# A change to a kernel

A Trainium2 kernel in Tile. Each change is traced through the code before it is run; then its result is given, and at the end why.

## The inputs

From the reference program:

~~~python
D_MODEL = 1024
BATCH = 1
SEQ = 256
DEPTH = 2
D_FF = 2816
GDN_HEADS = 8
GDN_DK = 128
GDN_DV = 128
GDN_CONV = 4
CHUNK = 64
CNV_CH = 1024
CNV_K = 31
W_Q = GDN_HEADS * GDN_DK
W_K = GDN_HEADS * GDN_DK
W_V = GDN_HEADS * GDN_DV
W_Z = GDN_HEADS * GDN_DV
W_BETA = GDN_HEADS
W_A = GDN_HEADS
W_GLU = 2 * CNV_CH
W_GATE = 2 * D_MODEL
SPLITS = [int(s) for s in np.cumsum([W_Q + W_K + W_V, W_Z, W_BETA, W_A, W_GLU])]
P_IN = W_Q + W_K + W_V + W_Z + W_BETA + W_A + W_GLU + W_GATE
RMS_EPS = 1e-6
LN_EPS = 1e-5
kernel_name = "hybrid_gdn_conformer_macaron_sandwich"
_drawn_inputs = setup_inputs
def setup_inputs(seed: int = 0) -> dict:
    key = jax.random.key(seed)
    ks = iter(jax.random.split(key, 40))
    def nrm(shape, scale):
        return jax.random.normal(next(ks), shape, jnp.float32) * scale
    def gain(shape):
        return 1.0 + 0.02 * jax.random.normal(next(ks), shape, jnp.float32)
    L = DEPTH
    inp = {}
    inp["x"] = nrm((BATCH, SEQ, D_MODEL), 1.0)
    inp["ffn1_norm_pre"] = gain((L, D_MODEL))
    inp["ffn1_norm_post"] = gain((L, D_MODEL))
    inp["ffn1_w_in"] = nrm((L, D_MODEL, 2 * D_FF), D_MODEL ** -0.5)
    inp["ffn1_w_out"] = nrm((L, D_FF, D_MODEL), D_FF ** -0.5)
    inp["mix_norm_pre"] = gain((L, D_MODEL))
    inp["mix_norm_post"] = gain((L, D_MODEL))
    inp["mix_w_in"] = nrm((L, D_MODEL, P_IN), D_MODEL ** -0.5)
    inp["gdn_conv_w"] = nrm((L, GDN_CONV, W_Q + W_K + W_V), GDN_CONV ** -0.5)
    inp["gdn_a_log"] = jnp.log(jax.random.uniform(next(ks), (L, GDN_HEADS), jnp.float32, 1.0, 16.0))
    dt = jnp.exp(jax.random.uniform(next(ks), (L, GDN_HEADS), jnp.float32, np.log(1e-3), np.log(1e-1)))
    inp["gdn_dt_bias"] = dt + jnp.log(-jnp.expm1(-dt))
    inp["gdn_norm_w"] = gain((L, GDN_DV))
    inp["gdn_w_o"] = nrm((L, GDN_HEADS * GDN_DV, D_MODEL), (GDN_HEADS * GDN_DV) ** -0.5)
    inp["cnv_pw1_b"] = nrm((L, W_GLU), 0.02)
    inp["cnv_dw_w"] = nrm((L, CNV_K, CNV_CH), CNV_K ** -0.5)
    inp["cnv_dw_b"] = nrm((L, CNV_CH), 0.02)
    inp["cnv_ln_g"] = gain((L, CNV_CH))
    inp["cnv_ln_b"] = nrm((L, CNV_CH), 0.02)
    inp["cnv_w_o"] = nrm((L, CNV_CH, D_MODEL), CNV_CH ** -0.5)
    inp["cnv_b_o"] = nrm((L, D_MODEL), 0.02)
    inp["mix_w_out"] = nrm((L, D_MODEL, D_MODEL), D_MODEL ** -0.5)
    inp["ffn2_norm_pre"] = gain((L, D_MODEL))
    inp["ffn2_norm_post"] = gain((L, D_MODEL))
    inp["ffn2_w_in"] = nrm((L, D_MODEL, 2 * D_FF), D_MODEL ** -0.5)
    inp["ffn2_w_out"] = nrm((L, D_FF, D_MODEL), D_FF ** -0.5)
    return inp
def setup_inputs(seed=0):
    import zlib
    import numpy as np
    out = dict(_drawn_inputs(seed))
    spreads = {}
    factors = {'ffn1_norm_post': 3.46,
     'mix_norm_post': 2.728,
     'gdn_norm_w': 10.726,
     'cnv_pw1_b': 3.37,
     'cnv_ln_g': 24.252,
     'cnv_ln_b': 23.626,
     'ffn2_norm_pre': 4.155,
     'ffn2_norm_post': 16.931,
     'cnv_b_o': 17.458}
    for name, (base, spread) in spreads.items():
        noise = np.random.default_rng([zlib.crc32(name.encode()), seed]).standard_normal(out[name].shape)
        drawn = base * np.exp(spread * noise) if base else spread * noise
        out[name] = __import__('jax').numpy.asarray(drawn.astype(out[name].dtype))
    for name, factor in factors.items():
        out[name] = (out[name] * factor).astype(out[name].dtype)
    return out
~~~

## The kernel

This version passes the check below. Parts that the changes do not touch are left out, as marked.

~~~python
from contextlib import ExitStack
import numpy as np
import concourse.bass as bass
import concourse.tile as tile
from concourse import mybir
from concourse._compat import with_exitstack
F32 = mybir.dt.float32
F32R = mybir.dt.float32r
I32 = mybir.dt.int32
AF = mybir.ActivationFunctionType
ALU = mybir.AluOpType
P = 128
D = 1024
SEQ = 256
NL = 2
DFF = 2816
H = 8
KW = 31
RING = 8
RMS_EPS = 1e-6
LN_EPS = 1e-5
NEG = -1e30
C_CW, C_DW, C_DB, C_BA, C_BG, C_LG, C_LB, C_NW = 0, 96, 344, 352, 360, 368, 376, 384
N_PCH = 385
R_F1PRE, R_F1POST, R_MPRE, R_MPOST, R_BO, R_F2PRE, R_F2POST = range(7)
K_ID, K_TRI, K_BLK, K_CM0, K_CM1, K_MASK = (128 * i for i in range(6))
class Stream:
    def __init__(self, nc, pool, pieces):
        self.nc, self.pool, self.pieces = nc, pool, pieces
        self.loaded, self.taken = [], 0
        self.nload = 0
        for _ in range(RING):
            self.load()
    def load(self):
        if self.nload >= len(self.pieces):
            return
        nc, src = self.nc, self.pieces[self.nload]
        n = src.shape[-1]
        raw = self.pool.tile([P, D], F32, name="raw", tag="raw", bufs=3)
        hi = self.pool.tile([P, D], F32R, name="whi", tag="whi", bufs=RING)
        lo = self.pool.tile([P, D], F32R, name="wlo", tag="wlo", bufs=RING)
# ... lines 42 to 46 left out
    def peek(self, i):
        return self.loaded[self.taken + i]
    def done(self):
        self.loaded[self.taken] = None
        self.taken += 1
        self.load()
@with_exitstack
def trunk(ctx: ExitStack, tc: tile.TileContext, x_in, consts, feat, pch, tokp,
# ... lines 55 to 57 left out
    cpool = ctx.enter_context(tc.tile_pool(name="const", bufs=1))
    ring = ctx.enter_context(tc.tile_pool(name="ring", bufs=1))
    slots = ctx.enter_context(tc.tile_pool(name="slots", bufs=1))
    work = ctx.enter_context(tc.tile_pool(name="work", bufs=1))
    psum = ctx.enter_context(tc.tile_pool(name="psum", bufs=1, space=bass.MemoryType.PSUM))
    dram = ctx.enter_context(tc.tile_pool(name="dram", bufs=1, space=bass.MemoryType.DRAM))
    def slot(i, shape, dt=F32, name=None):
        return slots.tile(shape, dt, name=name or f"s{i}", tag=f"s{i}")
    def small(n, name, dt=F32, bufs=2):
        return work.tile([P, n], dt, name=name, tag=f"sm_{name}", bufs=bufs)
    def tokt(name="tok", shape=None, dt=F32):
        return work.tile(shape or [P, 512], dt, name=name, tag="tok", bufs=4)
    def stt(name="st", shape=None):
        return work.tile(shape or [P, 256], F32, name=name, tag="st", bufs=4)
    def ps_mm():
        return psum.tile([P, 512], F32, name="mm", tag="mm", bufs=4)
    def ps_tr(shape=None):
        return psum.tile(shape or [P, 4, P], F32, name="tr", tag="tr", bufs=2)
    def ps_gd(shape=None):
        return psum.tile(shape or [P, 4, P], F32, name="gd", tag="gd", bufs=2)
    V, S, T = nc.vector, nc.scalar, nc.tensor
    cst = cpool.tile([P, 6 * P], F32, name="cst")
    nc.gpsimd.dma_start(cst, consts)
    ident = cst[:, K_ID:K_ID + P]
    tri = cst[:, K_TRI:K_TRI + P]
    blk = cst[:, K_BLK:K_BLK + P]
    cmask = [cst[:, K_CM0:K_CM0 + P], cst[:, K_CM1:K_CM1 + P]]
    negmask = cst[:, K_MASK:K_MASK + P]
    def xtile(tb):
        return slots.tile([P, D], F32, name=f"x{tb}", tag=f"x{tb}")
    x = [xtile(tb) for tb in range(2)]
    for tb in range(2):
        nc.sync.dma_start(x[tb], x_in[tb * P:(tb + 1) * P, :])
    pieces = []
    for l in range(depth):
        pieces += [w1i[l, i] for i in range(44)] + [w1o[l, i] for i in range(22)]
        m = [mw[l, i] for i in range(84)]
        pieces += m[:16] + [mkb[l, i] for i in range(4)] + [mkc[l, i] for i in range(2)] + m[16:]
        pieces += [w2i[l, i] for i in range(44)] + [w2o[l, i] for i in range(22)]
    st = Stream(nc, ring, pieces)
    def load_feat(l, r, si):
        t = slot(si, [P, D], name="wbc")
        nc.gpsimd.dma_start(t, feat[l, r:r + 1, :].broadcast_to([P, D]))
        return t
    def rsqrt(o, v, n):
        y = work.tile([P, n], F32, name="nw_y", tag=f"nw_y{n}", bufs=2)
        a = work.tile([P, n], F32, name="nw_a", tag=f"nw_a{n}", bufs=2)
        hv = work.tile([P, n], F32, name="nw_h", tag=f"nw_h{n}", bufs=2)
        V.tensor_scalar(y.bitcast(I32), v.bitcast(I32), 1, None, op0=ALU.logical_shift_right)
        V.tensor_scalar(y.bitcast(I32), y.bitcast(I32), -1, 0x5F3759DF, op0=ALU.mult, op1=ALU.add)
        V.tensor_scalar(hv, v, -0.5, None, op0=ALU.mult)
        for it in range(3):
            dst = o if it == 2 else y
            if n == 1:
                V.scalar_tensor_tensor(a, y, y, hv, op0=ALU.mult, op1=ALU.mult)
            else:
                V.tensor_tensor(a, y, y, op=ALU.mult)
                V.tensor_tensor(a, a, hv, op=ALU.mult)
            V.scalar_tensor_tensor(dst, a, 1.5, y, op0=ALU.add, op1=ALU.mult)
    def split(hi, lo, src):
        S.copy(hi, src)
        V.tensor_tensor(lo, src, hi.bitcast(F32), op=ALU.subtract)
    def pre(tb, wbc, xws):
        xw = slot(xws, [P, D], name="xw")
        hi = slots.tile([P, 8, P], F32R, name="xth", tag=f"xth{tb}")
        lo = slots.tile([P, 8, P], F32R, name="xtl", tag=f"xtl{tb}")
# ... lines 124 to 132 left out
        S.activation(junk, x[tb], AF.Square, accum_out=ss)
# ... lines 134 to 137 left out
    def post(tb, acc, wbc, half, fws, jks):
        fw = slot(fws, [P, D], name="fw")
        jk = slot(jks, [P, D], name="jk")
        ss = small(2, "ss2")
        for hf in range(2):
            cs = slice(hf * 512, hf * 512 + 512)
            S.activation(jk[:, cs], acc[hf], AF.Square, accum_out=ss[:, hf:hf + 1])
            V.scalar_tensor_tensor(fw[:, cs], acc[hf], half, wbc[:, cs], op0=ALU.mult, op1=ALU.mult)
        s1 = small(1, "ss1")
        V.tensor_tensor(s1, ss[:, 0:1], ss[:, 1:2], op=ALU.add)
        V.tensor_scalar(s1, s1, 1.0 / D, RMS_EPS, op0=ALU.mult, op1=ALU.add)
        r = small(1, "rpost")
        rsqrt(r, s1, 1)
        for hf in range(2):
            cs = slice(hf * 512, hf * 512 + 512)
            V.scalar_tensor_tensor(x[tb][:, cs], fw[:, cs], r, x[tb][:, cs], op0=ALU.mult, op1=ALU.add)
    def mm3(o, xh, xl, wh, wl, start, stop):
        T.matmul(o, xh, wh, start=start, stop=False)
        T.matmul(o, xh, wl, start=False, stop=False)
        T.matmul(o, xl, wh, start=False, stop=stop)
    def proj_in(xt, chunks, ev, fin):
        def run(c, tb, ps, drop):
            n, kp = chunks[c]
            for i in range(8 // kp):
                wh, wl = st.peek(0 if drop else run.at + i)
                for k in range(kp):
                    kt = i * kp + k
                    mm3(ps[:, :n], xt[tb][0][:, kt, :], xt[tb][1][:, kt, :],
                        wh[:, k * n:(k + 1) * n], wl[:, k * n:(k + 1) * n], kt == 0, kt == 7)
                if drop:
                    st.done()
        pss = {}
        run.at = 0
        for c in (0, 1):
            pss[c, 0] = ps_mm()
            run(c, 0, pss[c, 0], False)
            run.at += 8 // chunks[c][1]
        for c in (0, 1):
            ev(c, 0, pss[c, 0])
        for c in (0, 1):
            pss[c, 1] = ps_mm()
            run(c, 1, pss[c, 1], True)
            ev(c, 1, pss[c, 1])
            fin(c)
        for c in range(2, len(chunks)):
            n, kp = chunks[c]
            ps = [ps_mm(), ps_mm()]
            for i in range(8 // kp):
                wh, wl = st.peek(0)
                for tb in range(2):
                    for k in range(kp):
                        kt = i * kp + k
                        mm3(ps[tb][:, :n], xt[tb][0][:, kt, :], xt[tb][1][:, kt, :],
                            wh[:, k * n:(k + 1) * n], wl[:, k * n:(k + 1) * n], kt == 0, kt == 7)
                st.done()
            for tb in range(2):
                ev(c, tb, ps[tb])
            fin(c)
    def proj_out(lhs, nkt, ev):
        acc = [[ps_mm(), ps_mm()] for _ in range(2)]
        def go(kt, tb, w):
            ah, al = lhs(kt, tb)
            for hf in range(2):
                cs = slice(hf * 512, hf * 512 + 512)
                mm3(acc[tb][hf], ah, al, w[0][:, cs], w[1][:, cs], kt == 0, kt == nkt - 1)
        tail = nkt - RING
        kt = 0
        while kt < tail:
            b = min(2, tail - kt)
            for tb in range(2):
                for j in range(b):
                    go(kt + j, tb, st.peek(j))
            for j in range(b):
                st.done()
            kt += b
        for j in range(RING):
            go(tail + j, 0, st.peek(j))
        ev(0, acc[0])
        for j in range(RING):
            go(tail + j, 1, st.peek(0))
            st.done()
        ev(1, acc[1])
    def ffn(xt, l, wpost, after):
        act = []
        gated = {}
        def ev(c, tb, ps):
            a = tokt("ag", [P, 2, 256])
            S.activation(a[:, 0, :], ps[:, 0:256], AF.Silu, scale=xt[tb][2])
            V.scalar_tensor_tensor(a[:, 1, :], ps[:, 256:512], xt[tb][2], a[:, 0, :], op0=ALU.mult, op1=ALU.mult)
            if tb == 0:
                gated[c] = ps_tr([P, 2, 2, P])
            for k in range(2):
                T.transpose(gated[c][:, k, tb, :], a[:, 1, k * P:(k + 1) * P], ident)
        def fin(c):
            t = slot(c, [P, 2, 2, 2, P], F32R, name="act")
            split(t[:, 0], t[:, 1], gated.pop(c))
            act.append(t)
        proj_in(xt, [(512, 2)] * 11, ev, fin)
        wbc = load_feat(l, wpost, 17)
        def lhs(kt, tb):
            t = act[kt // 2]
            return t[:, 0, kt % 2, tb, :], t[:, 1, kt % 2, tb, :]
        def done(tb, acc):
            post(tb, acc, wbc, 0.5, 11 + tb, 13 + tb)
            after(tb)
        proj_out(lhs, 22, done)
    def mixer(xt, l, after_mix):
        pc = work.tile([P, N_PCH], F32, name="pc", tag="pc", bufs=1)
        nc.gpsimd.dma_start(pc, pch[l])
        tp = work.tile([P, 2, 16], F32, name="tp", tag="tp", bufs=1)
        nc.gpsimd.dma_start(tp, tokp[l].broadcast_to([P, 2, 16]))
        xs = [dram.tile([P, D], F32, name=f"xs{l}{tb}") for tb in range(2)]
        for tb in range(2):
            nc.gpsimd.dma_start(xs[tb], x[tb])
        rs = [xt[tb][2] for tb in range(2)]
        bgh = small(8, "bgh", bufs=1)
        V.tensor_scalar(bgh, pc[:, C_BG:C_BG + 8], 0.5, None, op0=ALU.mult)
        aexp = small(16, "aexp", bufs=1)
        S.activation(aexp, tp[:, 0, :], AF.Exp)
        def cw(t, j):
            return pc[:, C_CW + 4 * t + j:C_CW + 4 * t + j + 1]
        def dw(t, j):
            return pc[:, C_DW + KW * t + j:C_DW + KW * t + j + 1]
        def pcc(base, t):
            return pc[:, base + t:base + t + 1]
        def to_channels(stage, cols):
            tr = ps_tr([P, len(cols), 2, P])
            for i, c0 in enumerate(cols):
                for tb in range(2):
                    T.transpose(tr[:, i, tb, :], stage[tb][:, c0:c0 + P], ident)
            return tr.rearrange("p i b t -> p i (b t)")
        hT = [slot(0, [P, 4, SEQ], name="hT0"), slot(1, [P, 4, SEQ], name="hT1")]
        def h_of(t):
            return hT[t // 4][:, t % 4, :]
        def fin_glu(c, stage):
            for i in range(2):
                t = 2 * c + i
                tr = to_channels(stage, [i * P, 256 + i * P])
                sg = stt("sg")
                S.activation(sg, tr[:, 1, :], AF.Tanh, scale=0.5, bias=bgh[:, t:t + 1])
                S.activation(sg, sg, AF.Copy, scale=0.5, bias=0.5)
                V.scalar_tensor_tensor(h_of(t), tr[:, 0, :], pcc(C_BA, t), sg, op0=ALU.add, op1=ALU.mult)
        def conv31(t):
            h = h_of(t)
            acc = stt("cacc")
            S.activation(acc[:, 1:SEQ], h[:, 0:SEQ - 1], AF.Identity, scale=dw(t, KW - 2), bias=pcc(C_DB, t))
            S.copy(acc[:, 0:1], pcc(C_DB, t))
            for sh in range(2, KW):
                V.scalar_tensor_tensor(acc[:, sh:], h[:, :SEQ - sh], dw(t, KW - 1 - sh), acc[:, sh:],
                                       op0=ALU.mult, op1=ALU.add)
            V.scalar_tensor_tensor(h, h, dw(t, KW - 1), acc, op0=ALU.mult, op1=ALU.add)
        ba = small(32, "ba", bufs=1).rearrange("p (k g b h) -> p k g b h", k=2, g=2, b=2)
        def conv4(dst, src, t):
            acc = stt("c4")
            S.activation(acc, src, AF.Copy, scale=cw(t, 3))
            for sh in range(1, 4):
                V.scalar_tensor_tensor(acc[:, sh:], src[:, :SEQ - sh], cw(t, 3 - sh), acc[:, sh:],
                                       op0=ALU.mult, op1=ALU.add)
            S.activation(dst, acc, AF.Silu)
# ... lines 297 to 308 left out
        G = small(16, "G", bufs=1)
        DT = [None, None]
        GX = [None, None]
        def decays():
            pre_a = small(16, "pre_a", bufs=1)
            ein = small(32, "ein", bufs=1)
            V.tensor_tensor(pre_a, ba[:, 1].rearrange("p g b h -> p (g b h)"), tp[:, 1, :], op=ALU.add)
            V.tensor_copy(ein[:, 0:16], ba[:, 0].rearrange("p g b h -> p (g b h)"))
            V.scalar_tensor_tensor(ein[:, 16:32], pre_a, -1.0, pre_a, op0=ALU.mult, op1=ALU.max)
            eo = small(32, "eo", bufs=1)
            S.activation(eo, ein, AF.Exp, scale=-1.0)
            b1 = small(16, "b1", bufs=1)
            V.tensor_scalar(b1, eo[:, 0:16], 1.0, None, op0=ALU.add)
            V.reciprocal(beta, b1)
            e = eo[:, 16:32]
            q = small(16, "lq", bufs=1)
            V.tensor_scalar(q, e, 2.0, None, op0=ALU.add)
            V.reciprocal(q, q)
            s_ = small(16, "ls", bufs=1)
            V.tensor_tensor(s_, e, q, op=ALU.mult)
            s2 = small(16, "ls2", bufs=1)
            V.tensor_tensor(s2, s_, s_, op=ALU.mult)
            p = small(16, "lp", bufs=1)
            V.tensor_scalar(p, s2, 1.0 / 17, None, op0=ALU.mult)
            for k in (15, 13, 11, 9, 7, 5, 3):
                V.scalar_tensor_tensor(p, p, 1.0 / k, s2, op0=ALU.add, op1=ALU.mult)
            V.scalar_tensor_tensor(p, p, 1.0, s_, op0=ALU.add, op1=ALU.mult)
            m = small(16, "lm", bufs=1)
            V.tensor_scalar(m, pre_a, 0.0, None, op0=ALU.max)
            V.scalar_tensor_tensor(m, p, 2.0, m, op0=ALU.mult, op1=ALU.add)
            g = small(16, "g", bufs=1)
            V.scalar_tensor_tensor(g, m, -1.0, aexp, op0=ALU.mult, op1=ALU.mult)
            ps = ps_gd([P, 512])
            T.matmul(ps[:, 0:16], tri, g, start=True, stop=True)
            T.matmul(ps[:, 16:32], blk, g, start=True, stop=True)
            T.matmul(ps[:, 32:48], cmask[0], g, start=True, stop=True)
            T.matmul(ps[:, 48:64], cmask[1], g, start=True, stop=True)
            T.matmul(ps[0:16, 128:256], g, tri, start=True, stop=True)
            V.tensor_copy(G, ps[:, 0:16])
            xin = small(64, "xin", bufs=1)
            S.copy(xin, ps[:, 0:64])
            V.tensor_tensor(xin[:, 16:32], xin[:, 16:32], G, op=ALU.subtract)
            S.activation(ex, xin, AF.Exp)
            V.tensor_scalar(neg_eg, ex[:, 0:16], -1.0, None, op0=ALU.mult)
            gr = stt("gr", [P, P])[0:16]
            S.copy(gr, ps[0:16, 128:256])
            gd = dram.tile([16, P], F32, name=f"gd{l}")
            nc.gpsimd.dma_start(gd, gr)
            for gp in range(2):
                gx = slot(6 + gp, [P, 8, P], name="gx")
                row = gd[gp * 8:gp * 8 + 8, :].rearrange("a b -> (a b)").rearrange("(o n) -> o n", o=1)
                nc.gpsimd.dma_start(gx.rearrange("p a b -> p (a b)"), row.broadcast_to([P, D]))
                dt = slot(8 + gp, [P, 8, P], name="dt")
                for th in range(8):
                    V.scalar_tensor_tensor(dt[:, th, :], gx[:, th, :], G[:, gp * 8 + th:gp * 8 + th + 1], negmask,
                                           op0=ALU.subtract, op1=ALU.min)
                S.activation(dt, dt, AF.Exp)
                S.activation(gx, gx, AF.Exp)
                DT[gp], GX[gp] = dt, gx
        def k_head(gp, hl, src):
            conv4(kT[gp][:, hl, :], src, 8 + gp * 4 + hl)
        def k_tokens(gp):
            for tb in range(2):
                tr = ps_tr()
                for hl in range(4):
                    T.transpose(tr[:, hl, :], kT[gp][:, hl, tb * P:(tb + 1) * P], ident)
                S.copy(ktok[gp][:, tb * 4:tb * 4 + 4, :], tr)
                for hl in range(4):
                    th = gp * 8 + tb * 4 + hl
                    jk = stt("jk", [P, P])
                    S.activation(jk, ktok[gp][:, tb * 4 + hl, :], AF.Square, accum_out=ssk[:, th:th + 1])
            c = slice(gp * 8, gp * 8 + 8)
            ve = small(8, "ve")
            V.tensor_scalar(ve, ssk[:, c], 1e-6, None, op0=ALU.add)
            rsqrt(rk[:, c], ve, 8)
            V.tensor_tensor(irk[:, c], ve, rk[:, c], op=ALU.mult)
            V.tensor_tensor(sc[:, c], rk[:, c], rk[:, c], op=ALU.mult)
            V.tensor_tensor(sc[:, c], sc[:, c], beta[:, c], op=ALU.mult)
            V.tensor_tensor(kds[:, c], sc[:, c], ex[:, 16 + gp * 8:24 + gp * 8], op=ALU.mult)
        AT = [None, None]
        U = [None, None]
        dA = [dram.tile([8, 4, 32, 32], F32, name=f"dA{l}{gp}") for gp in range(2)]
        dU = dram.tile([64, 1024], F32, name=f"dU{l}")
        dTn = dram.tile([64, 1024], F32, name=f"dT{l}")
        def similarity(gp):
            at = slot(10 + gp, [P, 8, P], name="at")
            u = slot(12 + gp, [P, 8, P], name="u")
            nc.gpsimd.memset(u, 0.0)
            for tb in range(2):
                ps = ps_gd()
                for hl in range(4):
                    kk = kT[gp][:, hl, tb * P:(tb + 1) * P]
                    T.matmul(ps[:, hl, :], kk, kk, start=True, stop=True)
                for hl in range(4):
                    th = tb * 4 + hl
                    V.scalar_tensor_tensor(at[:, th, :], ps[:, hl, :], sc[:, gp * 8 + th:gp * 8 + th + 1],
                                           DT[gp][:, th, :], op0=ALU.mult, op1=ALU.mult)
            for j in range(4):
                js = slice(32 * j, 32 * j + 32)
                nc.gpsimd.dma_start(dA[gp][:, j].rearrange("t s c -> s t c"), at[js, :, js])
            AT[gp], U[gp] = at, u
        def inverse():
            ia = slot(16, [P, D], name="ia")
            iu = slot(17, [P, D], name="iu")
            for gp in range(2):
                nc.gpsimd.dma_start(ia[gp * 32:gp * 32 + 32, :],
                                    dA[gp].rearrange("t j s c -> (t j) (s c)"))
            V.memset(iu[0:64, :], 0.0)
            V.memset(iu[0:64, 0:1024:33], 1.0)
            a = ia.rearrange("p (s c) -> p s c", s=32)
            u = iu.rearrange("p (s c) -> p s c", s=32)
            for s in range(31):
                n, m = s + 1, 31 - s
                tmp = stt("itmp", [P, 256])[0:64, 0:n * m].rearrange("p (n m) -> p n m", n=n)
                V.tensor_tensor(tmp, u[0:64, 0:n, s:s + 1].broadcast_to([64, n, m]),
                                a[0:64, s:s + 1, s + 1:32].broadcast_to([64, n, m]), op=ALU.mult)
                V.tensor_tensor(u[0:64, 0:n, s + 1:32], u[0:64, 0:n, s + 1:32], tmp, op=ALU.subtract)
            it = slot(16, [P, D], name="it")
            V.tensor_copy(it[0:64, :].rearrange("p (c s) -> p c s", c=32), u[0:64].rearrange("p s c -> p c s"))
            nc.gpsimd.dma_start(dU, iu[0:64, :])
            nc.gpsimd.dma_start(dTn, it[0:64, :])
            du = dU.rearrange("(g t j) (s c) -> g t j s c", g=2, j=4, s=32)
            dt = dTn.rearrange("(g t j) (s c) -> g t j s c", g=2, j=4, s=32)
            for gp in range(2):
                for j in range(4):
                    js = slice(32 * j, 32 * j + 32)
                    nc.gpsimd.dma_start(U[gp][js, :, js], du[gp, :, j].rearrange("t s c -> s t c"))
                tn = stt("tn", [P, 8, 32])
                for j in (0, 2):
                    js = slice(32 * j, 32 * j + 32)
                    nc.gpsimd.dma_start(tn[js], dt[gp, :, j].rearrange("t s c -> s t c"))
                xs_ = stt("xs", [P, 8, 32])
                ps = ps_gd([P, 16, 32])
                for b in (0, 64):
                    for th in range(8):
                        T.matmul(ps[b + 32:b + 64, th, :], AT[gp][b:b + 32, th, b + 32:b + 64], tn[b:b + 32, th, :],
                                 start=True, stop=True)
                for b in (0, 64):
                    S.copy(xs_[b + 32:b + 64], ps[b + 32:b + 64, 0:8, :])
                for b in (0, 64):
                    for th in range(8):
                        T.matmul(ps[b:b + 32, 8 + th, :], xs_[b + 32:b + 64, th, :],
                                 U[gp][b + 32:b + 64, th, b + 32:b + 64], start=True, stop=True)
                for b in (0, 64):
                    S.activation(U[gp][b:b + 32, :, b + 32:b + 64], ps[b:b + 32, 8:16, :], AF.Copy, scale=-1.0)
        vr = [None, None]
        def v_tokens(gp, vT):
            t = slot(14 + gp, [P, 8, P], name="vr")
            for tb in range(2):
                tr = ps_tr()
                for hl in range(4):
                    T.transpose(tr[:, hl, :], vT[:, hl, tb * P:(tb + 1) * P], ident)
                for hl in range(4):
                    th = tb * 4 + hl
                    S.activation(t[:, th, :], tr[:, hl, :], AF.Copy, scale=irk[:, gp * 8 + th:gp * 8 + th + 1])
            vr[gp] = t
        qT = [None, None]
        qkT = [None, None]
        def q_tokens(gp):
            for tb in range(2):
                tr = ps_tr()
                for hl in range(4):
                    T.transpose(tr[:, hl, :], qT[gp][:, hl, tb * P:(tb + 1) * P], ident)
                for hl in range(4):
                    th = gp * 8 + tb * 4 + hl
                    jk = stt("jk", [P, P])
                    S.activation(jk, tr[:, hl, :], AF.Square, accum_out=ssq[:, th:th + 1])
            qk = slot(18 + gp, [P, 8, P], name="qk")
            for tb in range(2):
                ps = ps_gd()
                for hl in range(4):
                    c = slice(tb * P, (tb + 1) * P)
                    T.matmul(ps[:, hl, :], kT[gp][:, hl, c], qT[gp][:, hl, c], start=True, stop=True)
                for hl in range(4):
                    th = tb * 4 + hl
                    V.scalar_tensor_tensor(qk[:, th, :], ps[:, hl, :], sc[:, gp * 8 + th:gp * 8 + th + 1],
                                           DT[gp][:, th, :], op0=ALU.mult, op1=ALU.mult)
            qkT[gp] = qk
            qv = qT[gp].rearrange("p h (b t) -> p b h t", b=2)
            V.tensor_tensor(qv, qv, GX[gp].rearrange("p (b h) t -> p b h t", b=2), op=ALU.mult)
        def q_scale():
            ve = small(16, "vq", bufs=1)
            V.tensor_scalar(ve, ssq, 1e-6, None, op0=ALU.add)
            rsqrt(rq, ve, 16)
            V.tensor_scalar(rq, rq, P ** -0.5, None, op0=ALU.mult)
        wT = [None, None]
        def w_mats(gp):
            ug = slot(10 + gp, [P, 8, P], name="ug")
            for th in range(8):
                S.activation(ug[:, th, :], U[gp][:, th, :], AF.Copy, scale=neg_eg[:, gp * 8 + th:gp * 8 + th + 1])
            w = slot(8 + gp, [P, 8, P], name="wt")
            for tb in range(2):
                ps = ps_gd()
                for hl in range(4):
                    th = tb * 4 + hl
                    T.matmul(ps[:, hl, :], ktok[gp][:, th, :], ug[:, th, :], start=True, stop=True)
                S.copy(w[:, tb * 4:tb * 4 + 4, :], ps)
            for th in range(8):
                S.activation(ktok[gp][:, th, :], ktok[gp][:, th, :], AF.Copy,
                             scale=kds[:, gp * 8 + th:gp * 8 + th + 1])
            wT[gp] = w
        o = [None, None]
        state = [None, None]
        def scan(i):
            tb, hf = i // 2, i % 2
            r = slice(64 * hf, 64 * hf + 64)
            vn = [None, None]
            for gp in range(2):
                ps = ps_gd()
                for hl in range(4):
                    th = tb * 4 + hl
                    T.matmul(ps[r, hl, :], U[gp][r, th, r], vr[gp][r, th, :], start=True, stop=(i == 0))
                    if i:
                        T.matmul(ps[r, hl, :], wT[gp][:, th, r], state[gp][:, hl, :], start=False, stop=True)
                vn[gp] = tokt("vn", [P, 4, P])
                S.copy(vn[gp][r], ps[r])
            for gp in range(2):
                ps = ps_gd()
                for hl in range(4):
                    th = tb * 4 + hl
                    if i:
                        T.matmul(ps[r, hl, :], qT[gp][:, hl, tb * P + 64 * hf:tb * P + 64 * hf + 64],
                                 state[gp][:, hl, :], start=True, stop=False)
                    T.matmul(ps[r, hl, :], qkT[gp][r, th, r], vn[gp][r, hl, :], start=(i == 0), stop=True)
                S.copy(o[gp][r, tb * 4:tb * 4 + 4, :], ps[r])
            if i == 3:
                return
            for gp in range(2):
                ps = ps_gd()
                for hl in range(4):
                    T.matmul(ps[:, hl, :], ktok[gp][r, tb * 4 + hl, :], vn[gp][r, hl, :], start=True, stop=True)
                if i == 0:
                    state[gp] = work.tile([P, 4, P], F32, name="state", tag=f"state{gp}", bufs=1)
                    S.copy(state[gp], ps)
                else:
                    for hl in range(4):
                        c = 32 + hf * 16 + gp * 8 + tb * 4 + hl
                        V.scalar_tensor_tensor(state[gp][:, hl, :], state[gp][:, hl, :], ex[:, c:c + 1], ps[:, hl, :],
                                               op0=ALU.mult, op1=ALU.add)
        z = [None, None]
        gate = {}
        stage = {}
        chunks = [(512, 2)] * 4 + [(272, 2), (256, 4)] + [(512, 2)] * 11
        staged = None
        def ev(c, tb, ps):
            n = chunks[c][0]
            if c < 10:
                t = tokt("stg")
                if c == 4:
                    S.activation(ba[:, :, :, tb, :], ps[:, 0:16].rearrange("p (k g h) -> p k g h", k=2, g=2),
                                 AF.Copy, scale=rs[tb])
                    S.activation(t[:, 0:256], ps[:, 16:272], AF.Copy, scale=rs[tb])
                else:
                    S.activation(t[:, :n], ps[:, :n], AF.Copy, scale=rs[tb])
                stage[c, tb] = t
            elif c < 13:
                gp = c - 11
                if c == 10:
                    t = tokt("stg")
                    S.activation(t, ps, AF.Copy, scale=rs[tb])
                    stage[c, tb] = t
                else:
                    if tb == 0:
                        z[gp] = slot(2 + gp, [P, 8, P], name="z")
                    S.activation(z[gp][:, tb * 4:tb * 4 + 4, :], ps.rearrange("p (h d) -> p h d", h=4), AF.Silu,
                                 scale=rs[tb])
            else:
                k = c - 13
                if tb == 0:
                    gate[k] = slot((6, 7, 10, 11)[k], [P, 2, 512], name="gate")
                S.activation(gate[k][:, tb, :], ps, AF.Tanh, scale=rsh[tb])
        rsh = []
        for tb in range(2):
            t = small(1, f"rsh{tb}")
            V.tensor_scalar(t, rs[tb], 0.5, None, op0=ALU.mult)
            rsh.append(t)
        def heads(gp, n0, n, c0, which):
            for b in range(0, n, 2):
                tr = to_channels(staged, [c0 + (b + i) * P for i in range(2)])
                for i in range(2):
                    which(gp, n0 + b + i, tr[:, i, :])
        def fin(c):
            nonlocal staged
            if c < 11:
                staged = [stage.pop((c, 0)), stage.pop((c, 1))]
            if c < 4:
                fin_glu(c, staged)
                if c:
                    conv31(c - 1)
            elif c == 4:
                decays()
                heads(0, 0, 2, 0, k_head)
            elif c == 5:
                heads(0, 2, 2, 0, k_head)
                k_tokens(0)
                similarity(0)
            elif c == 6:
                heads(1, 0, 4, 0, k_head)
                k_tokens(1)
                similarity(1)
                inverse()
            elif c in (7, 8):
                gp = c - 7
                vT = slot(18 + gp, [P, 4, SEQ], name="vT")
                heads(gp, 0, 4, 0, lambda g, hl, src: conv4(vT[:, hl, :], src, 16 + g * 4 + hl))
                v_tokens(gp, vT)
                conv31(3 + gp)
            elif c in (9, 10):
                gp = c - 9
                qT[gp] = slot(16 + gp, [P, 4, SEQ], name="qT")
                heads(gp, 0, 4, 0, lambda g, hl, src: conv4(qT[g][:, hl, :], src, g * 4 + hl))
                q_tokens(gp)
                w_mats(gp)
                if gp == 1:
                    q_scale()
            elif c == 11:
                o[0] = slots.tile([P, 8, P], F32, name="o0", tag="x0")
                o[1] = slots.tile([P, 8, P], F32, name="o1", tag="x1")
                scan(0)
                conv31(5)
            elif c == 12:
                scan(1)
                conv31(6)
            elif c == 13:
                scan(2)
                conv31(7)
            elif c == 14:
                scan(3)
            if c == 14:
                conv_norm()
            if c == 15:
                o_norm()
        cT = [None, None]
        def conv_norm():
            xh = []
            for tb in range(2):
                stats = small(12, "bns").rearrange("p (a b) -> p a b", a=2)
                trs = []
                for hf in range(2):
                    tr = ps_tr()
                    for k in range(4):
                        T.transpose(tr[:, k, :], hT[hf][:, k, tb * P:(tb + 1) * P], ident)
                    V.bn_stats(stats[:, hf, :], tr.rearrange("p a b -> p (a b)"))
                    trs.append(tr)
# ... lines 653 to 662 left out
            for tb in range(2):
                if tb == 0:
                    hi, lo = slot(0, [P, 8, P], F32R, name="cth"), slot(1, [P, 8, P], F32R, name="ctl")
                else:
                    hi = slots.tile([P, 8, P], F32R, name="cth", tag="xth1")
                    lo = slots.tile([P, 8, P], F32R, name="ctl", tag="xtl1")
# ... lines 669 to 720 left out
        def ev_a(tb, acc):
            hi = slot(16 + tb, [P, 8, P], F32R, name="yth")
            lo = slot(18 + tb, [P, 8, P], F32R, name="ytl")
            for hf in range(2):
                gt = gate[hf][:, tb, :]
# ... lines 726 to 728 left out
                for k in range(4):
                    T.transpose(tr[:, k, :], gt[:, k * P:(k + 1) * P], ident)
                ks = slice(hf * 4, hf * 4 + 4)
                S.activation(hi[:, ks], tr, AF.Copy, scale=0.5)
                V.scalar_tensor_tensor(lo[:, ks], tr, 0.5, hi.bitcast(F32)[:, ks], op0=ALU.mult, op1=ALU.subtract)
            yT[tb] = (hi, lo)
        proj_out(lambda kt, tb: (cT[tb][0][:, kt, :], cT[tb][1][:, kt, :]), 8, ev_b)
        proj_out(lambda kt, tb: (oT[kt // 4][0][:, kt % 4, tb, :], oT[kt // 4][1][:, kt % 4, tb, :]), 8, ev_a)
        for tb in range(2):
            x[tb] = xtile(tb)
            nc.gpsimd.dma_start(x[tb], xs[tb])
        wbc = load_feat(l, R_MPOST, 5)
        def done(tb, acc):
            post(tb, acc, wbc, 1.0, 2 + tb, 8 + tb)
            after_mix(tb)
        proj_out(lambda kt, tb: (yT[tb][0][:, kt, :], yT[tb][1][:, kt, :]), 8, done)
    xt = [None, None]
    def make_pre(l, r, ws, xws):
        hold = {}
        def f(tb):
            if tb == 0:
                hold["w"] = load_feat(l, r, ws)
            xt[tb] = pre(tb, hold["w"], xws + tb)
        return f
    f = make_pre(0, R_F1PRE, 18, 15)
    f(0)
    f(1)
    for l in range(depth):
        ffn(list(xt), l, R_F1POST, make_pre(l, R_MPRE, 18, 15))
        mixer(list(xt), l, make_pre(l, R_F2PRE, 0, 6))
        def last(tb):
            nc.sync.dma_start(out[tb * P:(tb + 1) * P, :], x[tb])
        ffn(list(xt), l, R_F2POST, make_pre(l + 1, R_F1PRE, 18, 15) if l + 1 < depth else last)
def _pieces(w, cols, kp):
    s = w[:, :, cols]
    n_l, k, n = s.shape
    return s.reshape(n_l, k // (P * kp), kp, P, n).transpose(0, 1, 3, 2, 4).reshape(n_l, k // (P * kp), P, kp * n)
def _arrays(inputs, depth=NL):
    a = {k: np.asarray(v)[:depth] if k != "x" else np.asarray(v) for k, v in inputs.items()}
    cat = np.concatenate
    L = depth
    def ffn_in(w):
        return cat([_pieces(w, np.r_[256 * j:256 * j + 256, DFF + 256 * j:DFF + 256 * j + 256], 2)
                    for j in range(11)], axis=1)
    def dense(w):
        return _pieces(w, np.r_[0:D], 1)
    m = a["mix_w_in"]
    o_z, o_b, o_glu, o_g = 3072, 4096, 4112, 6160
    glu = [np.r_[o_glu + 256 * j:o_glu + 256 * j + 256, o_glu + D + 256 * j:o_glu + D + 256 * j + 256]
           for j in range(4)]
    k1 = [np.r_[1536:2048]]
    v = [np.r_[2048:2560], np.r_[2560:3072]]
    q = [np.r_[0:512], np.r_[512:1024]]
    z = [np.r_[o_z:o_z + 512], np.r_[o_z + 512:o_z + 1024]]
    gates = [np.r_[o_g + 512 * j:o_g + 512 * j + 512] for j in range(4)]
    mw = cat([_pieces(m, c, 2) for c in glu + k1 + v + q + z + gates]
             + [dense(a["cnv_w_o"]), dense(a["gdn_w_o"]), dense(a["mix_w_out"])], axis=1)
    mkb = _pieces(m, np.r_[o_b:o_b + 16, 1024:1280], 2)
    mkc = _pieces(m, np.r_[1280:1536], 4)
    def ch(t):
        return t.reshape(L, -1, P).transpose(0, 2, 1)
    pch = cat([
        a["gdn_conv_w"].reshape(L, 4, 24, P).transpose(0, 3, 2, 1).reshape(L, P, 96),
        a["cnv_dw_w"].reshape(L, KW, 8, P).transpose(0, 3, 2, 1).reshape(L, P, 8 * KW),
        ch(a["cnv_dw_b"]), ch(a["cnv_pw1_b"][:, :D]), ch(a["cnv_pw1_b"][:, D:]),
        ch(a["cnv_ln_g"]), ch(a["cnv_ln_b"]), a["gdn_norm_w"].reshape(L, P, 1)], axis=2)
    feat = np.stack([a["ffn1_norm_pre"], a["ffn1_norm_post"], a["mix_norm_pre"], a["mix_norm_post"],
                     a["cnv_b_o"], a["ffn2_norm_pre"], a["ffn2_norm_post"]], axis=1)
    def heads(t):
        return np.tile(t.reshape(L, 2, 1, 4), (1, 1, 2, 1)).reshape(L, 16)
    tokp = np.stack([heads(a["gdn_a_log"]), heads(a["gdn_dt_bias"])], axis=1).reshape(L, 1, 2, 16)
    i = np.arange(P)
    same = (i[:, None] // 64) == (i[None, :] // 64)
    upper = same & (i[:, None] <= i[None, :])
    consts = cat([np.eye(P), upper, same, np.tile((i < 64)[:, None], (1, P)), np.tile((i >= 64)[:, None], (1, P)),
# ... lines 804 to 808 left out
def kernel(**inputs):
# ... lines 810 to 814 left out
    args = [nc.dram_tensor(n, v.shape, mybir.dt.from_np(v.dtype), kind="ExternalInput").ap()
            for n, v in arrays.items()]
    res = nc.dram_tensor("out_0_dram", (SEQ, D), F32, kind="ExternalOutput").ap()
# ... lines 818 to 822 left out
~~~

## The check

Each version is built for the chip and then run in the instruction-level simulator with its race detector on. The run must end, and the outputs must be finite and agree with the reference within bounds. A version can fail by a data race, a semaphore race, a deadlock, NaN or inf, wrong values, a read of memory that it has not written, or a refusal by the build. The simulator fills memory that was never written with NaN and refuses most reads of bytes that still belong to an earlier tile. Tile gives a tile its slot at its first write; tiles of one tag take their slots in the order in which the code first writes them, while other ready work may be reordered; a deadlock over slots is found when the kernel is built.

## Change 1, to the kernel above

~~~diff
--- before.py
+++ after.py
@@ -77,7 +77,7 @@
         return psum.tile(shape or [P, 4, P], F32, name="gd", tag="gd", bufs=2)
     V, S, T = nc.vector, nc.scalar, nc.tensor
     cst = cpool.tile([P, 6 * P], F32, name="cst")
-    nc.gpsimd.dma_start(cst, consts)
+    nc.sync.dma_start(cst, consts)
     ident = cst[:, K_ID:K_ID + P]
     tri = cst[:, K_TRI:K_TRI + P]
     blk = cst[:, K_BLK:K_BLK + P]
@@ -92,12 +92,12 @@
     for l in range(depth):
         pieces += [w1i[l, i] for i in range(44)] + [w1o[l, i] for i in range(22)]
         m = [mw[l, i] for i in range(84)]
-        pieces += m[:16] + [mkb[l, i] for i in range(4)] + [mkc[l, i] for i in range(2)] + m[16:]
+        pieces += m[:4] + [mkb[l, i] for i in range(4)] + [mkc[l, i] for i in range(2)] + m[4:]
         pieces += [w2i[l, i] for i in range(44)] + [w2o[l, i] for i in range(22)]
     st = Stream(nc, ring, pieces)
     def load_feat(l, r, si):
         t = slot(si, [P, D], name="wbc")
-        nc.gpsimd.dma_start(t, feat[l, r:r + 1, :].broadcast_to([P, D]))
+        nc.sync.dma_start(t, feat[l, r:r + 1, :].broadcast_to([P, D]))
         return t
     def rsqrt(o, v, n):
         y = work.tile([P, n], F32, name="nw_y", tag=f"nw_y{n}", bufs=2)
@@ -155,7 +155,7 @@
         T.matmul(o, xh, wh, start=start, stop=False)
         T.matmul(o, xh, wl, start=False, stop=False)
         T.matmul(o, xl, wh, start=False, stop=stop)
-    def proj_in(xt, chunks, ev, fin):
+    def proj_in(xt, chunks, ev, fin, skew=True):
         def run(c, tb, ps, drop):
             n, kp = chunks[c]
             for i in range(8 // kp):
@@ -168,18 +168,19 @@
                     st.done()
         pss = {}
         run.at = 0
-        for c in (0, 1):
-            pss[c, 0] = ps_mm()
-            run(c, 0, pss[c, 0], False)
-            run.at += 8 // chunks[c][1]
-        for c in (0, 1):
-            ev(c, 0, pss[c, 0])
-        for c in (0, 1):
-            pss[c, 1] = ps_mm()
-            run(c, 1, pss[c, 1], True)
-            ev(c, 1, pss[c, 1])
-            fin(c)
-        for c in range(2, len(chunks)):
+        if skew:
+            for c in (0, 1):
+                pss[c, 0] = ps_mm()
+                run(c, 0, pss[c, 0], False)
+                run.at += 8 // chunks[c][1]
+            for c in (0, 1):
+                ev(c, 0, pss[c, 0])
+            for c in (0, 1):
+                pss[c, 1] = ps_mm()
+                run(c, 1, pss[c, 1], True)
+                ev(c, 1, pss[c, 1])
+                fin(c)
+        for c in range(2 if skew else 0, len(chunks)):
             n, kp = chunks[c]
             ps = [ps_mm(), ps_mm()]
             for i in range(8 // kp):
@@ -217,7 +218,7 @@
             go(tail + j, 1, st.peek(0))
             st.done()
         ev(1, acc[1])
-    def ffn(xt, l, wpost, after):
+    def ffn(xt, l, wpost, after, skew=True):
         act = []
         gated = {}
         def ev(c, tb, ps):
@@ -232,7 +233,7 @@
             t = slot(c, [P, 2, 2, 2, P], F32R, name="act")
             split(t[:, 0], t[:, 1], gated.pop(c))
             act.append(t)
-        proj_in(xt, [(512, 2)] * 11, ev, fin)
+        proj_in(xt, [(512, 2)] * 11, ev, fin, skew)
         wbc = load_feat(l, wpost, 17)
         def lhs(kt, tb):
             t = act[kt // 2]
@@ -243,12 +244,12 @@
         proj_out(lhs, 22, done)
     def mixer(xt, l, after_mix):
         pc = work.tile([P, N_PCH], F32, name="pc", tag="pc", bufs=1)
-        nc.gpsimd.dma_start(pc, pch[l])
+        nc.sync.dma_start(pc, pch[l])
         tp = work.tile([P, 2, 16], F32, name="tp", tag="tp", bufs=1)
-        nc.gpsimd.dma_start(tp, tokp[l].broadcast_to([P, 2, 16]))
+        nc.sync.dma_start(tp, tokp[l].broadcast_to([P, 2, 16]))
         xs = [dram.tile([P, D], F32, name=f"xs{l}{tb}") for tb in range(2)]
         for tb in range(2):
-            nc.gpsimd.dma_start(xs[tb], x[tb])
+            nc.sync.dma_start(xs[tb], x[tb])
         rs = [xt[tb][2] for tb in range(2)]
         bgh = small(8, "bgh", bufs=1)
         V.tensor_scalar(bgh, pc[:, C_BG:C_BG + 8], 0.5, None, op0=ALU.mult)
@@ -353,11 +354,11 @@
             gr = stt("gr", [P, P])[0:16]
             S.copy(gr, ps[0:16, 128:256])
             gd = dram.tile([16, P], F32, name=f"gd{l}")
-            nc.gpsimd.dma_start(gd, gr)
+            nc.sync.dma_start(gd, gr)
             for gp in range(2):
                 gx = slot(6 + gp, [P, 8, P], name="gx")
                 row = gd[gp * 8:gp * 8 + 8, :].rearrange("a b -> (a b)").rearrange("(o n) -> o n", o=1)
-                nc.gpsimd.dma_start(gx.rearrange("p a b -> p (a b)"), row.broadcast_to([P, D]))
+                nc.sync.dma_start(gx.rearrange("p a b -> p (a b)"), row.broadcast_to([P, D]))
                 dt = slot(8 + gp, [P, 8, P], name="dt")
                 for th in range(8):
                     V.scalar_tensor_tensor(dt[:, th, :], gx[:, th, :], G[:, gp * 8 + th:gp * 8 + th + 1], negmask,
@@ -389,7 +390,6 @@
         U = [None, None]
         dA = [dram.tile([8, 4, 32, 32], F32, name=f"dA{l}{gp}") for gp in range(2)]
         dU = dram.tile([64, 1024], F32, name=f"dU{l}")
-        dTn = dram.tile([64, 1024], F32, name=f"dT{l}")
         def similarity(gp):
             at = slot(10 + gp, [P, 8, P], name="at")
             u = slot(12 + gp, [P, 8, P], name="u")
@@ -405,38 +405,43 @@
                                            DT[gp][:, th, :], op0=ALU.mult, op1=ALU.mult)
             for j in range(4):
                 js = slice(32 * j, 32 * j + 32)
-                nc.gpsimd.dma_start(dA[gp][:, j].rearrange("t s c -> s t c"), at[js, :, js])
+                nc.sync.dma_start(dA[gp][:, j].rearrange("t s c -> s t c"), at[js, :, js])
             AT[gp], U[gp] = at, u
         def inverse():
             ia = slot(16, [P, D], name="ia")
-            iu = slot(17, [P, D], name="iu")
+            iu = slot(17, [P, 512], name="iu")
             for gp in range(2):
-                nc.gpsimd.dma_start(ia[gp * 32:gp * 32 + 32, :],
-                                    dA[gp].rearrange("t j s c -> (t j) (s c)"))
-            V.memset(iu[0:64, :], 0.0)
-            V.memset(iu[0:64, 0:1024:33], 1.0)
+                for par in range(2):
+                    p0 = par * 64 + gp * 32
+                    nc.sync.dma_start(ia[p0:p0 + 32, :], dA[gp].rearrange("t j s c -> (t j) (s c)"))
+            V.memset(iu, 0.0)
+            for par in range(2):
+                V.memset(iu[par * 64:par * 64 + 64, par:par + 511:34], 1.0)
             a = ia.rearrange("p (s c) -> p s c", s=32)
-            u = iu.rearrange("p (s c) -> p s c", s=32)
+            u = iu.rearrange("p (s c) -> p s c", s=16)
             for s in range(31):
-                n, m = s + 1, 31 - s
-                tmp = stt("itmp", [P, 256])[0:64, 0:n * m].rearrange("p (n m) -> p n m", n=n)
-                V.tensor_tensor(tmp, u[0:64, 0:n, s:s + 1].broadcast_to([64, n, m]),
-                                a[0:64, s:s + 1, s + 1:32].broadcast_to([64, n, m]), op=ALU.mult)
-                V.tensor_tensor(u[0:64, 0:n, s + 1:32], u[0:64, 0:n, s + 1:32], tmp, op=ALU.subtract)
-            it = slot(16, [P, D], name="it")
-            V.tensor_copy(it[0:64, :].rearrange("p (c s) -> p c s", c=32), u[0:64].rearrange("p s c -> p c s"))
-            nc.gpsimd.dma_start(dU, iu[0:64, :])
-            nc.gpsimd.dma_start(dTn, it[0:64, :])
+                n, m = s // 2 + 1, 31 - s
+                tmp = stt("itmp")[:, 0:n * m].rearrange("p (n m) -> p n m", n=n)
+                V.tensor_tensor(tmp, u[:, 0:n, s:s + 1].broadcast_to([P, n, m]),
+                                a[:, s:s + 1, s + 1:32].broadcast_to([P, n, m]), op=ALU.mult)
+                V.tensor_tensor(u[:, 0:n, s + 1:32], u[:, 0:n, s + 1:32], tmp, op=ALU.subtract)
+            dv = dU.rearrange("i (jj p c) -> p i jj c", p=2, c=32)
+            for par in range(2):
+                nc.sync.dma_start(dv[par], u[par * 64:par * 64 + 64])
             du = dU.rearrange("(g t j) (s c) -> g t j s c", g=2, j=4, s=32)
-            dt = dTn.rearrange("(g t j) (s c) -> g t j s c", g=2, j=4, s=32)
-            for gp in range(2):
+            for gp in (1, 0):
                 for j in range(4):
                     js = slice(32 * j, 32 * j + 32)
-                    nc.gpsimd.dma_start(U[gp][js, :, js], du[gp, :, j].rearrange("t s c -> s t c"))
+                    nc.sync.dma_start(U[gp][js, :, js], du[gp, :, j].rearrange("t s c -> s t c"))
+        def merge():
+            for gp in (1, 0):
                 tn = stt("tn", [P, 8, 32])
-                for j in (0, 2):
-                    js = slice(32 * j, 32 * j + 32)
-                    nc.gpsimd.dma_start(tn[js], dt[gp, :, j].rearrange("t s c -> s t c"))
+                for tb in range(2):
+                    ps = ps_gd()
+                    for hl in range(4):
+                        T.transpose(ps[:, hl, :], U[gp][:, tb * 4 + hl, :], ident)
+                    for b in (0, 64):
+                        S.copy(tn[b:b + 32, tb * 4:tb * 4 + 4, :], ps[b:b + 32, :, b:b + 32])
                 xs_ = stt("xs", [P, 8, 32])
                 ps = ps_gd([P, 16, 32])
                 for b in (0, 64):
@@ -548,13 +553,13 @@
         z = [None, None]
         gate = {}
         stage = {}
-        chunks = [(512, 2)] * 4 + [(272, 2), (256, 4)] + [(512, 2)] * 11
+        chunks = [(512, 2), (272, 2), (256, 4)] + [(512, 2)] * 14
         staged = None
         def ev(c, tb, ps):
             n = chunks[c][0]
             if c < 10:
                 t = tokt("stg")
-                if c == 4:
+                if c == 1:
                     S.activation(ba[:, :, :, tb, :], ps[:, 0:16].rearrange("p (k g h) -> p k g h", k=2, g=2),
                                  AF.Copy, scale=rs[tb])
                     S.activation(t[:, 0:256], ps[:, 16:272], AF.Copy, scale=rs[tb])
@@ -585,52 +590,56 @@
         def heads(gp, n0, n, c0, which):
             for b in range(0, n, 2):
                 tr = to_channels(staged, [c0 + (b + i) * P for i in range(2)])
+                src = tokt("csrc", [P, 2, SEQ])
+                S.copy(src, tr)
                 for i in range(2):
-                    which(gp, n0 + b + i, tr[:, i, :])
+                    which(gp, n0 + b + i, src[:, i, :])
         def fin(c):
             nonlocal staged
             if c < 11:
                 staged = [stage.pop((c, 0)), stage.pop((c, 1))]
-            if c < 4:
-                fin_glu(c, staged)
-                if c:
-                    conv31(c - 1)
-            elif c == 4:
+            if c == 0:
+                heads(1, 0, 4, 0, k_head)
+            elif c == 1:
                 decays()
                 heads(0, 0, 2, 0, k_head)
-            elif c == 5:
+                k_tokens(1)
+                similarity(1)
+            elif c == 2:
                 heads(0, 2, 2, 0, k_head)
                 k_tokens(0)
                 similarity(0)
-            elif c == 6:
-                heads(1, 0, 4, 0, k_head)
-                k_tokens(1)
-                similarity(1)
                 inverse()
+            elif c < 7:
+                fin_glu(c - 3, staged)
+                if c == 6:
+                    merge()
             elif c in (7, 8):
                 gp = c - 7
                 vT = slot(18 + gp, [P, 4, SEQ], name="vT")
                 heads(gp, 0, 4, 0, lambda g, hl, src: conv4(vT[:, hl, :], src, 16 + g * 4 + hl))
                 v_tokens(gp, vT)
-                conv31(3 + gp)
+                w_mats(gp)
+                conv31(gp)
             elif c in (9, 10):
                 gp = c - 9
                 qT[gp] = slot(16 + gp, [P, 4, SEQ], name="qT")
                 heads(gp, 0, 4, 0, lambda g, hl, src: conv4(qT[g][:, hl, :], src, g * 4 + hl))
                 q_tokens(gp)
-                w_mats(gp)
                 if gp == 1:
                     q_scale()
+                conv31(2 + gp)
             elif c == 11:
                 o[0] = slots.tile([P, 8, P], F32, name="o0", tag="x0")
                 o[1] = slots.tile([P, 8, P], F32, name="o1", tag="x1")
                 scan(0)
-                conv31(5)
+                conv31(4)
             elif c == 12:
                 scan(1)
-                conv31(6)
+                conv31(5)
             elif c == 13:
                 scan(2)
+                conv31(6)
                 conv31(7)
             elif c == 14:
                 scan(3)
@@ -736,7 +745,7 @@
         proj_out(lambda kt, tb: (oT[kt // 4][0][:, kt % 4, tb, :], oT[kt // 4][1][:, kt % 4, tb, :]), 8, ev_a)
         for tb in range(2):
             x[tb] = xtile(tb)
-            nc.gpsimd.dma_start(x[tb], xs[tb])
+            nc.sync.dma_start(x[tb], xs[tb])
         wbc = load_feat(l, R_MPOST, 5)
         def done(tb, acc):
             post(tb, acc, wbc, 1.0, 2 + tb, 8 + tb)
@@ -754,7 +763,7 @@
     f(0)
     f(1)
     for l in range(depth):
-        ffn(list(xt), l, R_F1POST, make_pre(l, R_MPRE, 18, 15))
+        ffn(list(xt), l, R_F1POST, make_pre(l, R_MPRE, 18, 15), skew=l > 0)
         mixer(list(xt), l, make_pre(l, R_F2PRE, 0, 6))
         def last(tb):
             nc.sync.dma_start(out[tb * P:(tb + 1) * P, :], x[tb])
@@ -781,7 +790,7 @@
     q = [np.r_[0:512], np.r_[512:1024]]
     z = [np.r_[o_z:o_z + 512], np.r_[o_z + 512:o_z + 1024]]
     gates = [np.r_[o_g + 512 * j:o_g + 512 * j + 512] for j in range(4)]
-    mw = cat([_pieces(m, c, 2) for c in glu + k1 + v + q + z + gates]
+    mw = cat([_pieces(m, c, 2) for c in k1 + glu + v + q + z + gates]
              + [dense(a["cnv_w_o"]), dense(a["gdn_w_o"]), dense(a["mix_w_out"])], axis=1)
     mkb = _pieces(m, np.r_[o_b:o_b + 16, 1024:1280], 2)
     mkc = _pieces(m, np.r_[1280:1536], 4)
~~~

### Trace

1. The hunks, in order.
 - `cst`, `wbc`, `pc`, `tp`, `xs`, `gd`, `gx`, `dA`, final `x` reload: DMA issue moves from `nc.gpsimd` to `nc.sync`.
 - `pieces`: `m[:4]`, then `mkb`, `mkc`, then `m[4:]`; ring tags `raw`, `whi`, `wlo`.
 - `proj_in`/`ffn`: a `skew` flag, false for the first ffn of layer 0; tags `mm`, `tok`, `tr`.
 - `dTn` dropped; `inverse` uses 128 partitions, with `iu` `[P, 512]` in slot 17 and `ia` in slot 16; `it` is gone.
 - `merge` split off: transposes of `U[gp]` into `gd` tiles, copied into `tn` (tag `st`).
 - `chunks` and `ev`: the 272 chunk is now index 1.
 - `heads`: new `csrc` tile, tag `tok`, 4 buffers.
 - `fin`: reordered. `w_mats(gp)` moves from c = 9, 10 to c = 7, 8; `merge` is at c = 6; the conv31 calls shift.
 - `_arrays`: `k1 + glu` instead of `glu + k1`.

2. DMA queues. Each moved transfer is F32 to F32, without accumulation or transpose, so nothing ties it to the GpSimd queue. The Trainium skill (DMA: Bandwidth & Descriptors) puts the limit on the SP queue at 65,535 descriptors per engine. The largest scatter, `dA[gp][:, j]` from `at[js, :, js]`, has 32 × 8 runs of 128 bytes, far below. Orderings through DRAM (`gd`, `dA`, `dU`, `xs`) are between tiles that Tile tracks, so semaphores are generated for them.

3. Pieces against chunks. k1 gives 4 pieces, (272, 2) gives 4 from `mkb`, (256, 4) gives 2 from `mkc`, then 14 chunks of 4. `mw` has 4 × 15 = 60 pieces plus 24 dense ones, 84 as before, and its first four are now k1. The skewed start peeks `run.at` 0..3 and 4..7, eight entries, equal to `RING = 8`. Without skew each chunk peeks index 0 and calls `done` four times. Consistent.

4. `ev` and `tok`. Chunk 1 writes `ba` and 256 columns of the stage; chunk 2 writes 256. Could `csrc` starve `tok`? First writes run stg(0,0), stg(1,0), stg(0,1), csrc, csrc, stg(1,1). The second csrc is copied after the transposes for b = 2, the last reads of stg(0,0) and stg(0,1), so those slots can go. stg(1,1) then takes a slot from the free pool while stg(1,0) stays live. With slots taken from a free pool this closes. `csrc` is written whole by `S.copy(src, tr)` (2 × 256 elements) before `conv4` reads it.

5. `inverse`. Partitions p0 = 0, 64, 32, 96 each get 32 rows of `dA`, so `ia` is completely loaded. `par:par + 511:34` hits 0, 34, …, 510 and 1, 35, …, 511: row jj, column 2·jj + par, the identity on rows split by parity. At s = 0, n = 1, m = 31; the odd half's row 1 has u = 0 at column 0, so nothing is subtracted. At s = 14, n·m = 8 × 17 = 136; at s = 30, 16 × 1. The 256-wide `itmp` holds the most. `dv[par]` is `[64, 16, 32]`, matching `u`, and row 2·jj + par lands in place in `dU`.

6. `merge`. `U[gp]` is zeroed by the memset in `similarity`, and the diagonal blocks come from `du`, so the transposes read written bytes. `ps[b:b + 32, :, b:b + 32]` is the transposed block at b, going to `tn[b:b + 32]`, exactly the rows that the matmuls read. GpSimd does not touch PSUM. It runs at c = 6, before the first `w_mats`. Closed.

7. Values needed early. `k_tokens(1)` uses `beta` and `ex`; it is called after `decays()` at c = 1. `similarity(1)` uses `DT[1]`, also from `decays`. `v_tokens(gp)` uses `irk`, written in `k_tokens`. `w_mats(gp)` uses `neg_eg`, `kds`, `ktok[gp]` and `U[gp]`, all made by c = 6. Its data inputs are ready at c = 7.

8. Slots taken by the moved `w_mats`. `ug = slot(10 + gp...)` follows `at` in slots 10 and 11; the last read of `AT[gp]` is in `merge`, c = 6. That closes. `w = slot(8 + gp, [P, 8, P], name="wt")` follows `dt = slot(8 + gp, [P, 8, P], name="dt")`. Where is the last read of `dt`? `q_tokens(gp)` has
 `V.scalar_tensor_tensor(qk[:, th, :], ps[:, hl, :], sc[...], DT[gp][:, th, :], ...)`,
 and it is called at c = 9, 10. Before the change `w_mats` came directly after `q_tokens`. Now `w_mats(0)` comes at c = 7 and `q_tokens(0)` at c = 9. A slot frees only after all accessors of its tile, and pool `slots` has `bufs=1`. So the first write of wt0 waits for the reads of dt0 in `q_tokens(0)`.

9. Can reordering rescue this? `q_tokens(0)` uses no data from wt0, so data alone form no cycle. The shared resource is tag `gd`, with `bufs=2`. `w_mats(0)` runs, for tb = 0 and 1: `ps = ps_gd()`, four matmuls, `S.copy(w[:, tb * 4:tb * 4 + 4, :], ps)`. Its two tiles, gdA and gdB, are first written ahead of every later `gd` tile in code order. gdA is released only after its S.copy, which waits for slot 8; gdB likewise. Both buffers are then held.

10. `q_tokens(0)` needs its own `ps = ps_gd()` for `T.matmul(ps[:, hl, :], kT[gp]..., qT[gp]...)`, and the V operation that reads DT reads that ps. In code order its `gd` tile also stands behind those of `w_mats(1)` at c = 8, which wait in the same way for dt1. The cycle is: wt0 copy → release of dt0 → `qk` operation of `q_tokens(0)` → a `gd` tile → release of gdA or gdB → wt0 copy. Reordering other ready work opens no edge of it, because the order of first writes within `gd` is kept.

11. Could the DT read be of another tile? `DT[gp], GX[gp] = dt, gx` is the only assignment, and the diff leaves the slot indices of dt and wt and the body of `q_tokens` unchanged. The lines left out between 297 and 308 come before `decays` and cannot rebind `DT` after it. The cycle stands.

12. Remaining places. vT and qk share slots 18 and 19, qT follows ia and iu in 16 and 17, gate at c ≥ 13 follows ug and gx: in each the later first write is coded after the earlier tile's last read. The conv31 calls cover t = 0..7 (0, 1, 2, 3, 4, 5, 6, 7), all after `fin_glu` at c = 3..6 and before `conv_norm`. `conv_norm`, `pre` and `load` are partly left out, and the finding does not rest on them.

13. Weighing. One fault was found: slot 8 + gp is requested for `wt` while `dt` still has readers coded later, and those readers need the `gd` buffers held by the waiting `w_mats`. It holds on every schedule and shows when slots are assigned in the build, before any value is computed. No data race or wrong value precedes it. The forecast is a deadlock over slots.

Verdict before the run: it deadlocks (chance of passing: 3 in 100).

### Result

The version deadlocked.

~~~text
DeadlockException: Deadlock detected!
Tile pc_8301 (needed by I-8302, InstDMACopy from kernel.py::247) is waiting for a slot of tag 'pc' (without tag= or offset=, a tile's tag is its name) of pool 'work' (bufs=1); all of that tag's slots are held by pc_1690.
Tile wbc_5045 (needed by I-5046, InstDMACopy from kernel.py::100) is waiting for a slot of tag 's5' of pool 'slots' (bufs=1); all of that tag's slots are held by kt1_1708.
Tile wbc_4691 (needed by I-4692, InstDMACopy from kernel.py::100) is waiting for a slot of tag 's4' of pool 'slots' (bufs=1); all of that tag's slots are held by kt0_1707.
Tile wt_2996 (needed by I-3002, InstTensorCopy from kernel.py::510) is waiting for a slot of tag 's8' of pool 'slots' (bufs=1); all of that tag's slots are held by dt_1973.
Tile gd_3196 (needed by I-3197, InstMatmult from kernel.py::509) is waiting for a slot of tag 'gd' (without tag= or offset=, a tile's tag is its name) of pool 'psum' (bufs=2); all of that tag's slots are held by gd_2997, gd_3003.
Tile z_3733 (needed by I-3734, InstActivation from kernel.py::578) is waiting for a slot of tag 's2' of pool 'slots' (bufs=1); all of that tag's slots are held by kT0_1705.
Tile z_3885 (needed by I-3886, InstActivation from kernel.py::578) is waiting for a slot of tag 's3' of pool 'slots' (bufs=1); all of that tag's slots are held by kT1_1706.
Tile mm_3981 (needed by I-3983, InstMatmult from kernel.py::155) is waiting for a slot of tag 'mm' (without tag= or offset=, a tile's tag is its name) of pool 'psum' (bufs=4); all of that tag's slots are held by mm_3659, mm_3660, mm_3811, mm_3812.
Tile whi_3996 (needed by I-3999, InstTensorCopy from kernel.py::43) is waiting for a slot of tag 'whi' (without tag= or offset=, a tile's tag is its name) of pool 'ring' (bufs=8); all of that tag's slots are held by whi_3674, whi_3692, whi_3710, whi_3728, whi_3826, whi_3844, whi_3862, whi_3880.
[cut]
~~~

## Trying a fix

Steps 8 to 10 found this: `wt_2996` waits for slot `s8`, held by `dt_1973`, while `gd_3196` waits for the buffers held by `gd_2997` and `gd_3003`. Slot 18 + gp is free after `v_tokens` if `qk` overwrites `dt` in place.

~~~diff
--- before.py
+++ after.py
@@ -479,5 +479,5 @@
                     jk = stt("jk", [P, P])
                     S.activation(jk, tr[:, hl, :], AF.Square, accum_out=ssq[:, th:th + 1])
-            qk = slot(18 + gp, [P, 8, P], name="qk")
+            qk = DT[gp]
             for tb in range(2):
                 ps = ps_gd()
@@ -502,5 +502,5 @@
             for th in range(8):
                 S.activation(ug[:, th, :], U[gp][:, th, :], AF.Copy, scale=neg_eg[:, gp * 8 + th:gp * 8 + th + 1])
-            w = slot(8 + gp, [P, 8, P], name="wt")
+            w = slot(18 + gp, [P, 8, P], name="wt")
             for tb in range(2):
                 ps = ps_gd()
~~~

`wt` now waits only for `vT`, whose last reads, the transposes in `v_tokens(gp)`, are coded before `w_mats(gp)`. `qk` replaces each element of `dt` after `similarity`, its only other reader after `decays`, and needs no new slot. `wt` and `qk` both live until `scan(3)`, before printed later users of slots 8, 9, 18 and 19. The space total stays. The risk is a hidden second fault in the reordered code or left-out lines; passing is likely. Chance of passing: 88 in 100.

The patched version passed the check.

The run confirms that new homes for `wt` and `qk` break the slot cycle with `w_mats(gp)` still at c = 7 and 8; it was not run on a chip, and neither hunk was tested alone. The patch cures the fault and adds little order: `wt` waits for the reads of `vT`. It gives up the intact `dt`, which `qk` overwrites. The other place to mend is the call, put after `q_tokens(gp)`.

## Why change 1 failed

The deciding rule comes from the stated check: tiles of one tag are first written in code order, so a call that waits with every buffer of a tag in hand stops each later user of that tag. In the passing kernel the last reader of `dt` was coded before `w_mats(gp)`, and that order protected the shared slot.

On a chip. The build stops while the instructions are being ordered, so no program exists and nothing reaches a chip.

The trace in hindsight. Steps 8 to 10 decided it. The message prints the wait of `wt_2996` for `dt_1973` and the two held `gd` buffers. Its waiter `gd_3196` comes from line 509, the matmul of `w_mats`, so it is a tile of `w_mats(1)`: it waits for a `gd` buffer before dt1 comes into play, and the `gd` tile of `q_tokens(0)` stands behind it.

Step 2 is false in "The largest scatter, `dA[gp][:, j]`": that one has 32 × 8 = 256 runs, while each `dv[par]` transfer from `u` has 64 × 16 = 1024 runs of 128 bytes. Its conclusion stands, as 1024 is far below 65,535.

Step 11 reasoned about left-out lines; the message naming `dt_1973` settles that doubt. The patched version leaves the other hunks of change 1 as they were, so the doubts closed in steps 3 to 7 are settled for the check, among them step 7's claim that the inputs of `w_mats` are ready at c = 7. Of step 12, slots 18 and 19 are settled with `wt` after `vT`, not with `qk`.

To carry over. When a call is moved earlier in a Tile kernel, find for each slot that it takes the last coded access of the tile that held the slot, and check whether that access needs, directly or behind other tiles of a tag, a buffer that the moved call holds while it waits.
